# A change to a kernel

A Trainium2 kernel in raw Bass for eight cores. Each change is traced through the code before it is run; then its result is given, and at the end why.

## The inputs

From the reference program:

~~~python
D_MODEL = 1024
BATCH = 1
SEQ = 2048
DEPTH = 1
CONV_WIDTH = D_MODEL
CONV_K = 3
MLA_HEADS = 8
QK_NOPE = 128
QK_ROPE = 64
V_HEAD = 128
Q_LORA = 384
KV_LORA = 256
MLA_WIDTH = MLA_HEADS * V_HEAD
ROPE_THETA = 10000.0
Q_BLOCK = 128
EPS = 1e-6
_SEGMENTS = [CONV_WIDTH, CONV_WIDTH, CONV_WIDTH, CONV_WIDTH,
             Q_LORA, KV_LORA, QK_ROPE, MLA_WIDTH,
             D_MODEL, D_MODEL]
N_IN = int(sum(_SEGMENTS))
SPLIT_POINTS = [int(v) for v in np.cumsum(_SEGMENTS)[:-1]]
kernel_name = "hybrid_conv_mla_gated_merge"
_drawn_inputs = setup_inputs
def setup_inputs(seed: int = 0) -> dict:
    key = jax.random.key(seed)
    ks = jax.random.split(key, 20)
    f32 = jnp.float32
    def w(k, shape, fan_in):
        return jax.random.normal(k, shape, f32) * (fan_in ** -0.5)
    def gain(k, shape):
        return 1.0 + 0.01 * jax.random.normal(k, shape, f32)
    x = jax.random.normal(ks[0], (BATCH, SEQ, D_MODEL), f32)
    c = jax.random.normal(ks[1], (BATCH, D_MODEL), f32)
    positions = jnp.broadcast_to(jnp.arange(SEQ, dtype=jnp.int32)[None, :], (BATCH, SEQ))
    return {
        "x": x,
        "c": c,
        "positions": positions,
        "w_ada": w(ks[2], (DEPTH, D_MODEL, 3 * D_MODEL), D_MODEL) * 0.1,
        "b_ada": 0.01 * jax.random.normal(ks[3], (DEPTH, 3 * D_MODEL), f32),
        "g_pre": gain(ks[4], (DEPTH, D_MODEL)),
        "w_in": w(ks[5], (DEPTH, D_MODEL, N_IN), D_MODEL),
        "conv_w": w(ks[6], (DEPTH, CONV_K, CONV_WIDTH), CONV_K),
        "w_conv_out": w(ks[7], (DEPTH, CONV_WIDTH, D_MODEL), CONV_WIDTH),
        "g_q": gain(ks[8], (DEPTH, Q_LORA)),
        "w_uq": w(ks[9], (DEPTH, Q_LORA, MLA_HEADS * (QK_NOPE + QK_ROPE)), Q_LORA),
        "g_kv": gain(ks[10], (DEPTH, KV_LORA)),
        "w_ukv": w(ks[11], (DEPTH, KV_LORA, MLA_HEADS * (QK_NOPE + V_HEAD)), KV_LORA),
        "w_mla_out": w(ks[12], (DEPTH, MLA_WIDTH, D_MODEL), MLA_WIDTH),
        "w_out": w(ks[13], (DEPTH, D_MODEL, D_MODEL), D_MODEL),
        "g_post": gain(ks[14], (DEPTH, D_MODEL)),
    }
def setup_inputs(seed=0):
    import zlib
    import numpy as np
    out = dict(_drawn_inputs(seed))
    spreads = {}
    factors = {'b_ada': 5.474,
     'g_pre': 8.0,
     'g_q': 22.993,
     'w_uq': 6.15,
     'g_kv': 24.445,
     'w_ukv': 3.416,
     'w_mla_out': 3.444,
     'g_post': 64.0}
    for name, (base, spread) in spreads.items():
        noise = np.random.default_rng([zlib.crc32(name.encode()), seed]).standard_normal(out[name].shape)
        drawn = base * np.exp(spread * noise) if base else spread * noise
        out[name] = __import__('jax').numpy.asarray(drawn.astype(out[name].dtype))
    for name, factor in factors.items():
        out[name] = (out[name] * factor).astype(out[name].dtype)
    return out
~~~

## The kernel

This version passes the check below. Parts that the changes do not touch are left out, as marked.

~~~python
from contextlib import ExitStack
import numpy as np
import concourse.bass as bass
from concourse import mybir
CORES = 8
P = 128
SEQ, D = 2048, 1024
KD = D // P
SB = SEQ // P
RUN = P // CORES
OWN = SB * RUN
TB = OWN // P
CONV_K = 3
# ... lines 14 to 17 left out
HEADS, NOPE, ROPE, VD = 8, 128, 64, 128
HALF = ROPE // 2
Q_LORA, KV_LORA = 384, 256
KQ, KL = Q_LORA // P, KV_LORA // P
# ... lines 22 to 26 left out
CH = 512
# ... lines 28 to 34 left out
C_BADA = 0
C_GPRE = C_BADA + 3 * KD
C_GQ = C_GPRE + KD
C_CONV = C_GQ + KQ
C_GPOST = C_CONV + CONV_K * KD
C_ROW = C_GPOST + KD
N_CST = C_ROW + 1
# ... lines 42 to 64 left out
GKV_IN, HMASK_IN, INVF_IN = (D, KV_LORA), (D + KV_LORA, HALO), (D + KV_LORA + HALO, HALF)
# ... lines 66 to 70 left out
    at = START_LOADS.index
# ... lines 72 to 80 left out
def _unit(kind, i, tile=None):
    if tile is not None and tile not in W_TILES:
        W_TILES.append(tile)
        TILES.append(tile)
    UNITS.append((kind, i, W_TILES.index(tile) if tile is not None else None))
def _behind(*work):
    EXTRA.setdefault(len(UNITS) - 1, []).append(work)
def _plan():
    for b in range(SB):
        _unit("kv", b, ("xt", b))
    w1 = 0
    for j in range(KQ):
        _unit("qlat", j, ("w1", w1))
        w1 += 1
    stat = 0
    for i in range(KD):
        for kind in "vcbz":
            _unit(kind, i, ("w1", w1))
            w1 += 1
            if (kind, i) == ("c", 1):
                _unit("qss", 0)
# ... lines 102 to 105 left out
                stat += 1
        if 1 <= i <= KL + 1:
            _unit("kvb", i - 1)
    for j in range(KD):
        _unit("ga", j, ("w1", w1 + j))
# ... lines 111 to 122 stand in the diff
        _behind("level", 2 * j, 2 * j + 2)
        if j in (5, 6):
            _unit("gg", j - 5)
        if j in (4, 6):
            _unit("kt", (j // 2 - 2, KL))
# ... lines 128 to 147 stand in the diff
            _behind("high", j // 3)
        if j in (4, 7):
            _behind("low", j // 3 - 1)
        if j in (1, 2, 4, 5, 7):
            first = {1: 4, 2: 6, 4: 8, 5: 10, 7: 12}[j]
            _behind("scale", first, first + 2)
        if j in (2, 3, 5, 6):
            _unit("kt", ((j - 2) // 3, (j - 2) % 3))
    for j in range(KD):
        _unit("zz", j, ("w1", w1 + j))
        if j == 0:
            _behind("scale", 14, 16)
        if j == 2:
            _behind("high", 3)
            _behind("low", 2)
        if j == 5:
# ... lines 164 to 174 stand in the diff
W_FINAL = len(W_TILES)
for _t in [("uv", i) for i in range(2)] + [("mo", i) for i in range(KD)] + [("wo", i) for i in range(KD)]:
    W_TILES.append(_t)
    TILES.append(_t)
UNIT_AT = {(kind, i): n for n, (kind, i, _) in enumerate(UNITS)}
# ... lines 180 to 187 left out
DEEP_TO = TILE_AT[("w1", KQ + 5 * KD + 2)]
# ... lines 189 to 197 left out
for _kind, _i, _ in UNITS:
    if _kind == "qr":
# ... lines 200 to 272 left out
def build(nc, xo, xtok, pos, cst, crow, gkv, invf, hmask, wada, xall, xt, w1, kvw, uq, qr, uk, uv, mo, wo, out):
    with ExitStack() as ctx:
# ... lines 275 to 278 left out
        def at(name, kib, shape, dt=F32):
            return nc.alloc_sbuf_tensor_at(name, [P] + list(shape), dt, offset=base + int(kib * 1024))
        ones = at("ones", 0, [P])
        ident = at("ident", 0.5, [P])
        ident_b = at("ident_b", 1, [P], BF16)
        mask_b = at("mask_b", 1.25, [P], BF16)
        consts = at("consts", 1.5, [N_CST])
        ada = at("ada", 1.8125, [3 * KD])
        a_col = at("a_col", 1.90625, [KD])
        g_col = at("g_col", 1.9375, [KD])
# ... lines 289 to 299 left out
        k_gain = at("k_gain", 2.59375, [KL])
# ... lines 301 to 308 left out
        R = 13.5625
# ... lines 310 to 320 left out
        x_own = at("x_own", R, [TB, D])
        o_fin = at("o_fin", R + 16, [TB, D])
        R += 28
        qn_hi = at("qn_hi", R, [KQ, OWN], F32R)
        qn_lo = at("qn_lo", R + 3, [KQ, OWN], F32R)
# ... lines 326 to 331 left out
        qd_hi = at("qd_hi", R, [HEADS, OWN], F32R)
        qd_lo = at("qd_lo", R + 8, [HEADS, OWN], F32R)
        o_lat = at("o_lat", R, [KL, HEADS, SB, RUN])
# ... lines 335 to 340 left out
        v_t = at("v_t", R + 18, [2, EXT])
        u_t = at("u_t", R + 20.25, [2, SB, RUN + PAD])
        cv_t = at("cv_t", R + 22.5, [2, OWN])
        y_t = at("y_t", R + 24.5, [2, OWN])
        m_a = at("m_a", R + 18, [KD, OWN])
# ... lines 346 to 353 stand in the diff
        R += 40
        k_rope = at("k_rope", R, [2, 4, P])
        rt = at("rt", R + 4, [4, 4, HALF])
        sg_t = at("sg_t", R + 4, [2, OWN])
        o_n = at("o_n", R, [4, KV_LORA])
# ... lines 359 to 375 left out
        q_sq = at("q_sq", R + 20, [KQ, OWN])
# ... lines 377 to 383 left out
        diag = at("diag", R + 28, [KD, P])
# ... lines 385 to 432 left out
        gate_done = sem("gate_done")
# ... lines 434 to 442 left out
        diag_ready = sem("diag_ready")
# ... lines 444 to 453 left out
        u_act = sem("u_act")
# ... lines 455 to 498 left out
        def bank(n):
            return psum[:, n % 8, :]
        def wait_free(eng, n):
            eng.wait_ge(p_free[n % 8], n // 8 + 1)
        def free(ins, n):
            ins.then_inc(p_free[n % 8], 1)
        def unit(*key):
            return UNIT_AT[key]
# ... lines 507 to 512 left out
        def w_buffer_free(eng, j):
# ... lines 514 to 520 left out
            elif f < 2:
                eng.wait_ge(f_full, (f + 1) * HEADS // 2)
            elif f < 2 + KD:
                eng.wait_ge(f_full, HEADS + f - 1)
# ... lines 525 to 544 left out
        def key_columns(k):
            half = 2 * D
# ... lines 547 to 551 left out
        def _(sp):
# ... lines 553 to 559 left out
            def load(s):
# ... lines 561 to 565 left out
                if RAW_BEFORE[s] is not None:
                    before = TILES[RAW_BEFORE[s]]
                    if before[0] == "gate":
                        sp.wait_ge(gate_done, before[1] + 1)
# ... lines 570 to 575 left out
            def load_rows():
                for row, (first, n) in ((gkv, GKV_IN), (hmask, HMASK_IN), (invf, INVF_IN)):
                    sp.dma_start(rows_in[0:1, first:first + n], row).then_inc(row_in, 16)
            def load_start(t):
# ... lines 580 to 582 left out
                elif kind == "kw":
                    for part in range(KL + 1):
                        _, part_i, width = latent_columns(part)
                        first = part_i.start + i * KD // 2 * width
# ... lines 587 to 594 left out
            for n, t in enumerate(START_LOADS):
                load_start(t)
                if n == 0:
                    sp.dma_start(consts[:], cst).then_inc(cst_in, 16)
                if n == 1:
                    load_rows()
            for s, t in enumerate(TILES):
# ... lines 602 to 607 left out
                if t == M_A_BEHIND:
                    for j in range(KD):
                        wait_free(sp, unit("ya", j))
                    sp.dma_start(m_a_d.ap(), m_a[:]).then_inc(ma_out, 16)
                if t == GATE_B_BEHIND:
                    for j in range(KD):
                        wait_free(sp, unit("gb", j))
# ... lines 615 to 625 left out
            for tb in range(TB):
# ... lines 627 to 629 left out
            sp.wait_ge(out_done, 16 * 2 * TB)
        def subtract(eng, out_, x, hi):
            return eng.tensor_tensor(out_, x, hi.bitcast(F32), ALU.subtract)
        def latents(heads, late):
            blocks = slice(OL_EARLY, SB) if late else slice(0, OL_EARLY)
            cols = slice(blocks.start * RUN, blocks.stop * RUN)
            return (o_lat[:, :, heads, blocks].rearrange("p a h b r -> p a h (b r)"),
                    ol_hi[:, :, heads, cols], ol_lo[:, :, heads, cols])
        def latents_low(eng, heads, part, signal):
            x, hi, lo = latents(heads, part == HEADS // 2)
            eng.wait_ge(ol_hi_r, part + 1)
            subtract(eng, lo, x, hi).then_inc(signal, 1)
        def two_heads(pair):
            return slice(2 * pair, 2 * pair + 2)
        @blk.gpsimd
        def _(pool):
            pool.memset(ones[:], 1.0).then_inc(ready, 1)
            pool.memset(ident[:], 0.0).then_inc(ready, 1)
            pool.memset(ident_b[:], 0.0).then_inc(ready, 1)
            pool.wait_ge(ready, 3)
            for m in (ident, ident_b):
# ... lines 651 to 654 left out
            def angles(step):
# ... lines 656 to 667 left out
                elif step > 1:
                    turn = (2048.0, 1.0)[(step - 2) // TURN_STEPS]
                    s = (step - 2) % TURN_STEPS
                    if s == 0:
                        ins = pool.tensor_scalar(turns[:], ang[:], float(1.0 / (2.0 * np.pi * turn)), ROUND,
                                                 ALU.mult, ALU.add)
# ... lines 674 to 680 left out
            def key_level():
                pool.wait_ge(st_step, 5)
                wait_free(pool, unit("kvb", KL))
# ... lines 684 to 689 left out
            def key_turn(g):
# ... lines 691 to 693 left out
                if g == 0:
                    pool.wait_ge(tab_sin, 4)
                    pool.wait_ge(qn_lo_r, KQ)
# ... lines 697 to 703 left out
                if g >= 2:
                    pool.wait_ge(p_full, unit("kt", (g - 2, KL)) + 1)
# ... lines 706 to 710 left out
            def h_low(k):
                pool.wait_ge(hhi_ready, k + 1)
                subtract(pool, h_lo[:, k, :], h_f[:, k, :], h_hi[:, k, :]).then_inc(hlo_ready, 1)
            for k in range(KD):
                h_low(k)
            for step in range(TAB_STEPS):
                pool.wait_ge(p_full, unit("v", 0) + step + 1)
# ... lines 718 to 722 left out
        def _(act):
            act.wait_ge(ready, 1)
            act.activation(o_t[:, 0, 3:4], ones[:, 0:1], ACT.Sqrt)
            for f in range(2):
                act.wait_ge(c_full, f + 1)
                act.activation(c_row[:, f * CH:(f + 1) * CH], psum[:, 5 + f, :], ACT.Copy).then_inc(c_ready, 1)
            def prepare(t):
# ... lines 730 to 733 left out
                elif t in W_AT:
# ... lines 735 to 737 left out
                    act.activation(w_split(j)[0][:, 0:tile_width(t)], x, ACT.Copy).then_inc(whi, 1)
# ... lines 739 to 748 left out
            def own_rows(half):
                act.wait_ge(xr_ready, 1 + half)
                act.wait_ge(col_step, KD + 2)
                for k in range(half * KD // 2, (half + 1) * KD // 2):
                    act.activation(h_f[:, k, :], h_f[:, k, :], ACT.Identity, bias=ada[:, k:k + 1],
                                   scale=a_col[:, k:k + 1]).then_inc(hf_ready, 1)
                    act.wait_ge(hf_ready, k + 1)
                    act.activation(h_hi[:, k, :], h_f[:, k, :], ACT.Copy).then_inc(hhi_ready, 1)
            for kind, i in START_LOADS:
                if kind == "xt" and i < FIRST:
                    act.wait_ge(x_in[i], 16)
                    act.activation(x_hi[i][:], x_raw[i][:], ACT.Copy).then_inc(x_hi_r, 1)
# ... lines 761 to 763 left out
            for row, (first, n) in ((half_mask, HMASK_IN), (inv_f, INVF_IN)):
                act.activation(row[:], psum[:, 7, first - D:first - D + n], ACT.Copy).then_inc(c_ready, 1)
            act.activation(k_gain[:], psum[:, 7, 0:KL], ACT.Copy).then_inc(c_ready, 1)
# ... lines 767 to 770 left out
            def y_high(i):
                act.wait_ge(y_ready, i + 1)
                act.activation(y_hi[:, i, :], y_t[:, i % 2, :], ACT.Copy).then_inc(yhi_r, 1)
            def key_extra(what, first=0, end=0):
# ... lines 775 to 783 left out
                elif what == "scale":
                    act.wait_ge(lt_step, 5)
                    for b in range(first, end):
                        act.activation(lat[:, b, :], lat[:, b, :], ACT.Copy, scale=kv_t[:, 2, b:b + 1]).then_inc(lat_n, 1)
                elif what == "high":
                    blocks = slice(4 * first, 4 * first + 4)
                    act.wait_ge(lat_n, 4 * first + 4)
                    act.activation(kn_hi[:, blocks, :], lat[:, blocks, :], ACT.Copy).then_inc(kn_hi_r, 1)
            place = START - 1
            for n, (kind, i, _) in enumerate(UNITS):
# ... lines 794 to 802 left out
                elif kind == "v":
# ... lines 804 to 807 left out
                    if i >= 2:
                        wait_free(act, unit("c", i - 2))
                    act.activation(v_t[:, i % 2, 0:OWN], bank(n)[:, 0:OWN], ACT.Copy).then_inc(u_act, 1)
                    if i == 3:
                        for k in range(KQ):
                            act.wait_ge(qn_f, k + 1)
                            act.activation(qn_hi[:, k, :], q_lat[:, k, :], ACT.Copy).then_inc(qn_hi_r, 1)
                elif kind == "c" and i == KD - 1:
                    act.wait_ge(tab_step, TAB_STEPS)
                    act.activation(s_half[:], ang[:], ACT.Sin, scale=0.5).then_inc(tab_sin, 1)
# ... lines 818 to 820 left out
                elif kind in ("z", "zz"):
                    act.wait_ge(p_full, n + 1)
                    if kind == "zz" and i < 2:
                        wait_free(act, unit("z", KD - 2 + i))
                        act.wait_ge(rotated, 2 * TB)
                    elif i >= 2:
                        wait_free(act, unit(kind, i - 2))
                    if kind == "z" and i >= 2:
                        act.wait_ge(y_ready, i - 1)
                    act.activation(sg_t[:, i % 2, :], bank(n)[:, 0:OWN], ACT.Sigmoid).then_inc(u_act, 1)
                elif kind in ("ga", "gb"):
# ... lines 832 to 840 left out
                    free(act.activation(dst[:, i, :], bank(n)[:, 0:OWN], ACT.Sigmoid), n)
                elif kind == "gg":
                    act.wait_ge(p_full, n + 1)
                    free(act.activation(gg[:, i * CH:(i + 1) * CH], bank(n), ACT.Copy), n)
                elif kind == "kvb":
                    cols, _, width = latent_columns(i)
                    act.wait_ge(p_full, n + 1)
                    free(act.activation(kv_bias[:, cols], bank(n)[:, 0:width], ACT.Copy), n)
                elif kind == "kv":
                    if i == 6:
                        for half in range(2):
                            rows = slice(half * KD // 2, (half + 1) * KD // 2)
                            act.wait_ge(xo_in[half], 16)
# ... lines 854 to 860 left out
                elif kind == "kt":
                    g, a = i
                    cols = slice(g * CH, (g + 1) * CH)
                    dst = kT_hi[:, a, cols] if a < KL else kr_hi[:, cols]
                    act.wait_ge(p_full, n + 1)
                    act.activation(dst, bank(n), ACT.Copy).then_inc(u_act, 1)
                elif kind == "q":
# ... lines 868 to 874 stand in the diff
                    dst = qr_s[:, 8 * tb:8 * tb + 8, 4 * half:4 * half + 4, :].rearrange("p b h r -> p h b r")
                    src = bank(n).rearrange("p (h b r) -> p h b r", h=4, b=8)
                    for h in range(4):
# ... lines 878 to 888 stand in the diff
            def exponentials(u, first, end):
                for b, c, s_bank, off, w in CHUNKS[u][first:end]:
                    if c == 0:
                        act.wait_ge(nm_ready, b + 1)
                    if off == 0 and u >= 2:
                        act.wait_ge(t_full, P_LAST[u - 2] + 1)
                    act.activation(probs[:, u % 2, off:off + w], psum[:, s_bank, 0:w], ACT.Exp,
                                   bias=neg_max[:, b:b + 1], scale=SCALE,
                                   accum_out=row_sum[:, b, c:c + 1]).then_inc(s_free[s_bank], 1)
            exponentials(0, 0, len(CHUNKS[0]))
            for what, u, i in STEPS:
                if what == "turn":
# ... lines 901 to 905 left out
                    act.activation(pt_hi[:, g % 3, 0:w], psum[:, 4 + k % 2, 0:w], ACT.Copy).then_inc(pt_hi_r, 1)
                    if len(A_UNITS[u]) == 1:
                        exponentials(u, i + EXP_AHEAD, i + EXP_AHEAD + 1)
                    if u == len(A_UNITS) - 1:
# ... lines 910 to 912 left out
                        for pair in OL_PAIRS[i]:
                            x, hi, _ = latents(two_heads(pair), False)
                            act.activation(hi, x, ACT.Copy).then_inc(ol_hi_r, 1)
# ... lines 916 to 931 left out
            act.activation(hi, x, ACT.Copy).then_inc(ol_hi_r, 1)
            for f in range(F_EARLY, 4):
                prepare(W_TILES[W_FINAL + f])
            for h in range(HEADS):
                act.wait_ge(f_free[h % 4], h // 4 + 1)
                act.activation(o_hi[:, h, :], o_g[:, h, :], ACT.Copy).then_inc(og_hi_r, 1)
            prepare(W_TILES[W_FINAL + 4])
            for n in range(KD):
                prepare(W_TILES[W_FINAL + RING_F + n])
                act.wait_ge(m_ready, n + 1)
                act.activation(m_hi[:, n, :], m_a2[:, n, :], ACT.Copy).then_inc(m_hi_r, 1)
# ... lines 943 to 955 left out
        def _(dve):
            def newton(r, root, mean, step, done):
# ... lines 958 to 963 left out
                dve.scalar_tensor_tensor(out=r, in0=root, scalar=1.5, in1=r, op0=ALU.add, op1=ALU.mult).then_inc(step, 1)
# ... lines 965 to 967 left out
            dve.tensor_scalar(mask_b[:], iota_f[:], consts[:, C_ROW:C_ROW + 1], MASKED, ALU.is_gt, ALU.mult).then_inc(ready, 1)
            def modulation(t, column):
                x = tile_in(dve, t)
                dve.scalar_tensor_tensor(out=x, in0=x, scalar=1.0, in1=c_row[:], op0=ALU.mult, op1=ALU.mult,
                                         accum_out=ada[:, column:column + 1])\
                   .then_inc(ada_done if t[0] == "ada" else gate_done, 1)
            def prepare(t):
# ... lines 975 to 977 left out
                elif t in W_AT:
# ... lines 979 to 982 left out
                    subtract(dve, lo[:, cols], raw_tile(TILE_AT[t])[:, cols], hi[:, cols]).then_inc(wlo, 1)
            dve.tensor_scalar(scale_b[:], consts[:, C_BADA + KD:C_BADA + 2 * KD], 1.0, None, ALU.add).then_inc(col_step, 1)
            dve.wait_ge(col_step, 1)
            def tree():
                for half in range(2):
                    rows = squares[:, half * KD // 2:(half + 1) * KD // 2, :]
                    dve.wait_ge(sq_ready, half + 1)
                    dve.tensor_tensor(rows[:, 0:2, :], rows[:, 0:2, :], rows[:, 2:4, :], ALU.add).then_inc(sqs_ready, 1)
                    dve.wait_ge(sqs_ready, 2 * half + 1)
                    dve.tensor_tensor(rows[:, 0, :], rows[:, 0, :], rows[:, 1, :], ALU.add).then_inc(sqs_ready, 1)
                dve.wait_ge(sqs_ready, 4)
                dve.tensor_tensor(squares[:, 0, :], squares[:, 0, :], squares[:, KD // 2, :], ALU.add).then_inc(sqs_ready, 1)
            def own_root():
                dve.wait_ge(ss_ready, 1)
                dve.tensor_scalar(r_o[:, 0, :], psum[:, R_BANK, 0:len(EXT_AT)], 1.0 / D, EPS, ALU.mult, ALU.add).then_inc(ro_step, 1)
# ... lines 998 to 1008 left out
            def shift(first, end):
                for k in range(first, end):
                    modulation(("ada", KD + k), k)
                if end == KD:
                    dve.wait_ge(ada_done, 2 * KD)
                    dve.tensor_tensor(ada[:, 0:KD], ada[:, 0:KD], consts[:, C_BADA:C_BADA + KD], ALU.add).then_inc(col_step, 1)
# ... lines 1015 to 1022 left out
            for kind, i in START_LOADS:
                if kind == "xt" and i < FIRST:
                    dve.wait_ge(x_hi_r, i + 1)
                    subtract(dve, x_low[i][:], x_raw[i][:], x_hi[i][:]).then_inc(x_lo_r, 1)
# ... lines 1027 to 1039 left out
            def y_low(i):
                dve.wait_ge(yhi_r, i + 1)
                subtract(dve, y_lo[:, i, :], y_t[:, i % 2, :], y_hi[:, i, :]).then_inc(ylo_r, 1)
            def key_extra(what, first=0, end=0):
                if what == "level":
                    for b in range(first, end):
                        dve.scalar_tensor_tensor(out=lat[:, b, :], in0=lat[:, b, :], scalar=r_tok[:, b:b + 1],
                                                 in1=kv_bias[:, 0:KV_LORA], op0=ALU.mult, op1=ALU.add).then_inc(lat_a, 1)
                elif what == "mean":
                    dve.wait_ge(lat_sq, SB)
                    dve.tensor_scalar(kv_t[:, 0, :], kv_ss[:], 1.0 / KV_LORA, EPS, ALU.mult, ALU.add).then_inc(lt_step, 1)
# ... lines 1051 to 1053 left out
                elif what == "low":
                    blocks = slice(4 * first, 4 * first + 4)
                    dve.wait_ge(kn_hi_r, first + 1)
                    dve.wait_ge(p_full, unit("kt", (first, KL - 1)) + 1)
                    subtract(dve, kn_lo[:, blocks, :], lat[:, blocks, :], kn_hi[:, blocks, :]).then_inc(kn_lo_r, 1)
            place = START - 1
            for n, (kind, i, _) in enumerate(UNITS):
# ... lines 1061 to 1066 left out
                if kind == "v":
# ... lines 1068 to 1078 left out
                    if i == 4:
                        for k in range(KQ):
                            dve.wait_ge(qn_hi_r, k + 1)
                            subtract(dve, qn_lo[:, k, :], q_lat[:, k, :], qn_hi[:, k, :]).then_inc(qn_lo_r, 1)
                    if i >= 2:
                        wait_free(dve, unit("c", i - 2))
                    dve.wait_ge(u_act, ACT_UNITS[n])
                    free(dve.tensor_tensor(v_t[:, i % 2, OWN:EXT], bank(n)[:, OWN:EXT], half_mask[:], ALU.mult), n)
                elif kind == "c":
                    dve.wait_ge(p_full, n + 1)
                    wait_free(dve, unit("v", i))
# ... lines 1090 to 1097 left out
                    for tap in range(CONV_K):
# ... lines 1099 to 1102 left out
                        else:
                            dve.wait_ge(cv_step, 3 * i + tap)
                            dve.scalar_tensor_tensor(out=cv, in0=u, scalar=w_tap, in1=cv, op0=ALU.mult,
                                                     op1=ALU.add).then_inc(cv_step, 1)
                elif kind == "b":
                    dve.wait_ge(p_full, n + 1)
                    dve.wait_ge(cv_step, 3 * i + 3)
                    free(dve.tensor_tensor(cv_t[:, i % 2, :], x, cv_t[:, i % 2, :], ALU.mult), n)
                    if i >= 1:
                        y_low(i - 1)
                elif kind == "z":
                    dve.wait_ge(u_act, ACT_UNITS[n])
                    if i >= 2:
                        dve.wait_ge(ylo_r, i - 1)
                    free(dve.tensor_tensor(y_t[:, i % 2, :], x, sg_t[:, i % 2, :], ALU.mult), n)
                    wait_free(dve, n)
                    wait_free(dve, unit("b", i))
# ... lines 1120 to 1124 left out
                elif kind == "ga" and i == 4:
                    dve.wait_ge(stat_done, SB)
                    dve.tensor_scalar(st_t[:, 0, :], x_ss[:], 1.0 / D, EPS, ALU.mult, ALU.add).then_inc(st_step, 1)
                elif kind == "ga" and i == 6:
                    dve.wait_ge(st_root, 1)
                    newton(r_tok[:], st_t[:, 1, :], st_t[:, 0, :], st_step, 1)
                    wait_free(dve, unit("kvb", KL))
                elif kind == "ga" and i == 1:
                    dve.wait_ge(tab_sin, 2)
                    dve.scalar_tensor_tensor(out=cos_t[:], in0=s_half[:], scalar=-2.0, in1=s_half[:],
                                             op0=ALU.mult, op1=ALU.mult).then_inc(tab_sin, 1)
# ... lines 1136 to 1152 stand in the diff
                elif kind == "zz":
                    dve.wait_ge(u_act, ACT_UNITS[n])
                    free(dve.tensor_tensor(zgate[:, i, :], x, sg_t[:, i % 2, :], ALU.mult), n)
                elif kind == "qss":
                    dve.wait_ge(p_full, n + 1)
                    free(dve.tensor_scalar(r_q[:, 0, :], x, 1.0 / Q_LORA, EPS, ALU.mult, ALU.add), n)
# ... lines 1159 to 1178 left out
                elif kind == "kt":
                    g, a = i
                    cols = slice(g * CH, (g + 1) * CH)
                    hi, lo = (kT_hi[:, a, cols], kT_lo[:, a, cols]) if a < KL else (kr_hi[:, cols], kr_lo[:, cols])
                    dve.wait_ge(u_act, ACT_UNITS[n])
# ... lines 1184 to 1190 stand in the diff
                    q2 = x.rearrange("p (h d) -> p h d", h=4)[:, :, HALF:ROPE]
                    c, s_ = (t[:, SB + tb, :].unsqueeze(1).to_broadcast([P, 4, HALF]) for t in (cos_t, sin_t))
                    dve.wait_ge(p_full, n + 1)
                    dve.wait_ge(rotated, ROTARY[i])
                    dve.tensor_tensor(rt[:, 0], q1, c, ALU.mult)
                    dve.tensor_tensor(rt[:, 1], q2, s_, ALU.mult)
                    dve.tensor_tensor(rt[:, 2], q1, s_, ALU.mult)
                    free(dve.tensor_tensor(rt[:, 3], q2, c, ALU.mult), n)
                    wait_free(dve, n)
                    if half:
                        dve.wait_ge(p_full, unit("qrt", (tb, 0)) + 1)
                    for d in range(2):
                        dve.tensor_tensor(q_rope[tb][:, :, d * ROPE:d * ROPE + HALF], rt[:, 0], rt[:, 1], ALU.subtract)
                        ins = dve.tensor_tensor(q_rope[tb][:, :, d * ROPE + HALF:(d + 1) * ROPE], rt[:, 2], rt[:, 3], ALU.add)
                    ins.then_inc(rotated, 1)
                elif kind == "qrt":
                    tb, half = i
                    dve.wait_ge(u_act, ACT_UNITS[n])
                    rows = slice(ROPE, P)
                    src = bank(n).rearrange("p (h b r) -> p h b r", h=4, b=8)
                    dst = qr_s[:, 8 * tb:8 * tb + 8, 4 * half:4 * half + 4, :].rearrange("p b h r -> p h b r")
                    for h in range(4):
# ... lines 1213 to 1222 stand in the diff
            maxima = [0]
            def row_maximum(u, i):
                b, c, s_bank, _, w = CHUNKS[u][i]
                dve.wait_ge(s_full, CHUNK_N[b, c] + 1)
# ... lines 1227 to 1238 left out
            def normalise(b):
# ... lines 1240 to 1242 left out
                dve.tensor_reduce(total[:, b:b + 1], row_sum[:, b, 0:b // 4 + 1], AX.X, ALU.add).then_inc(iv_step, 1)
# ... lines 1244 to 1251 left out
            for what, u, i in STEPS:
                if what == "scores":
                    row_maximum(u + 1, i)
                elif what == "turn":
# ... lines 1256 to 1258 left out
                    subtract(dve, pt_lo[:, g % 3, 0:w], psum[:, 4 + k % 2, 0:w], pt_hi[:, g % 3, 0:w]).then_inc(t_free[k % 2], 1)
# ... lines 1260 to 1266 left out
            def gated_low(h):
                dve.wait_ge(og_hi_r, h + 1)
                subtract(dve, o_lo[:, h, :], o_g[:, h, :], o_hi[:, h, :]).then_inc(og_lo_r, 1)
# ... lines 1270 to 1284 left out
            def merged_low(n):
                dve.wait_ge(m_hi_r, n + 1)
                subtract(dve, m_lo[:, n, :], m_a2[:, n, :], m_hi[:, n, :]).then_inc(m_lo_r, 1)
            for n in range(KD):
                prepare(W_TILES[W_FINAL + RING_F + n])
                dve.wait_ge(f_full, HEADS + n + 1)
                dve.wait_ge(og_lo_r, HEADS)
# ... lines 1292 to 1295 left out
                dve.tensor_tensor(m_a2[:, n, :], m_a2[:, n, :], e_t[:, n, :], ALU.add).then_inc(m_ready, 1)
# ... lines 1297 to 1302 left out
            for tb in range(TB):
                st = lambda n: o_t[:, tb, n:n + 1]
                def gained(f):
                    half = slice(f * CH, (f + 1) * CH)
                    dve.wait_ge(o_sq_r, 2 * tb + f + 1)
                    dve.tensor_tensor(o_fin[:, tb, half], psum[:, 2 * tb + f, :], gg[:, half], ALU.mult).then_inc(o_gained, 1)
                dve.wait_ge(o_sq_r, 2 * tb + 1)
                dve.tensor_scalar(st(0), o_ss[:, tb, 0:1], 1.0 / D, EPS, ALU.mult, ALU.add).then_inc(o_step, 1)
# ... lines 1311 to 1313 left out
                dve.scalar_tensor_tensor(out=st(0), in0=o_ss[:, tb, 1:2], scalar=1.0 / D, in1=st(0), op0=ALU.mult,
                                         op1=ALU.add).then_inc(o_step, 1)
# ... lines 1316 to 1319 left out
                for f in range(2):
                    half = slice(f * CH, (f + 1) * CH)
                    dve.scalar_tensor_tensor(out=o_fin[:, tb, half], in0=o_fin[:, tb, half], scalar=st(2),
                                             in1=x_own[:, tb, half], op0=ALU.mult, op1=ALU.add).then_inc(o_done, 1)
        @blk.tensor
        def _(pe):
            def passes(out_, a, b, start, stop):
                pe.matmul(out_, a[0], b[1], start=start, stop=False)
                pe.matmul(out_, a[1], b[0], start=False, stop=False)
                return pe.matmul(out_, a[0], b[0], start=False, stop=stop)
# ... lines 1330 to 1334 left out
            for a in range(KL):
                first = GKV_IN[0] + a * P
                pe.matmul(psum[:, 7, a:a + 1], rows_in[0:1, first:first + P], ones[0:1, 0:1], start=True, stop=True,
                          skip_group_check=True)
            first = HMASK_IN[0]
# ... lines 1340 to 1357 left out
            def columns(pair, k, n=P):
                return tuple(x[:, k * n:(k + 1) * n] for x in pair)
# ... lines 1360 to 1366 left out
            for n, (kind, i, j) in enumerate(UNITS):
# ... lines 1368 to 1395 left out
                elif kind == "qss":
                    for k in range(KQ):
                        wait_free(pe, unit("qlat", k))
                        ins = pe.matmul(o[:, 0:OWN], ones[:], q_sq[:, k, :], start=k == 0, stop=k == KQ - 1)
                elif kind == "gg":
                    pe.wait_ge(diag_ready, 3)
                    for k in range(4):
                        ins = pe.matmul(o[:, k * P:(k + 1) * P], ones[:], diag[:, 4 * i + k, :], start=True, stop=True,
# ... lines 1404 to 1411 left out
                elif kind == "kv":
                    for k in range(KD):
                        ins = passes(o[:, 0:KVW], columns(w, k), (kw_hi[:, k, :], kw_lo[:, k, :]), k == 0, k == KD - 1)
                elif kind == "kt":
                    g, a = i
                    if a < KL:
                        pe.wait_ge(lat_n, 4 * g + 4)
                    else:
                        pe.wait_ge(key_turned, g + 1)
                    for b in range(4):
                        src = lat[:, 4 * g + b, a * P:(a + 1) * P] if a < KL else k_rope[:, g % 2, b, :]
                        ins = pe.transpose(o[:, b * P:(b + 1) * P], src, ident[:])
# ... lines 1424 to 1432 stand in the diff
                    for k in range(KQ):
                        ins = passes(o[:, 0:OWN], (qn_hi[:, k, toks], qn_lo[:, k, toks]), columns(w, k, 256), k == 0,
                                     k == KQ - 1)
                elif kind == "qrt":
                    tb, half = i
                    pe.wait_ge(rotated, ROTARY[i] + 1)
# ... lines 1439 to 1447 stand in the diff
            pe.wait_ge(kn_lo_r, SB // 4)
            for what, u, i in STEPS:
                if what == "scores":
                    b, c, s_bank, _, w = CHUNKS[u + 1][i]
                    cols = slice(c * CH, c * CH + w)
                    o = psum[:, s_bank, 0:w]
                    use = BANK_USE[b, c][1]
# ... lines 1455 to 1461 stand in the diff
                    ins = pe.matmul(o, qr_s[:, b].rearrange("p h r -> p (h r)"), kr_hi[:, cols], start=False, stop=not last)
                    if last:
                        if b == 0:
                            pe.wait_ge(ready, 7)
                        ins = pe.matmul(o[:, w - P:w], ident_b[:], mask_b[:], start=False, stop=True)
                    ins.then_inc(s_full, 1)
                elif what == "turn":
# ... lines 1469 to 1471 left out
                    for m, (b, key, off) in enumerate(GROUPS[u][i]):
# ... lines 1473 to 1475 left out
                        ins = pe.transpose(psum[:, 4 + k % 2, m * P:(m + 1) * P], probs[:, u % 2, off:off + P], ident[:])
                    ins.then_inc(t_full, 1)
                elif what == "sum":
# ... lines 1479 to 1481 left out
                    for m, (b, key, _) in enumerate(keys):
                        if key == 0 and b >= 2:
                            pe.wait_ge(acc_free, b - 1)
                        ins = passes(psum[:, 6 + b % 2, 0:KV_LORA],
# ... lines 1486 to 1501 left out
            for h in range(HEADS):
                j = W_FINAL + h // 4
                split_ready(j)
                if h in (0, HEADS // 2):
                    pe.wait_ge(ol_lo_r, HEADS // 2 + 1 + h // (HEADS // 2))
# ... lines 1507 to 1576 left out
        "uq": tiles(heads_q[:, :, :NOPE].reshape(Q_LORA, HEADS * NOPE)).reshape(4, 2, P, Q_LORA)
# ... lines 1578 to 1589 left out
        at = _np.concatenate([own, _np.maximum(halo, 0)])
# ... lines 1591 to 1608 left out
    got = _np.stack([_np.asarray(r.results[core]["out"]).reshape(SB, RUN, D) for core in range(CORES)], axis=1)
    return got.reshape(1, SEQ, D)
~~~

## The check

Each version is built for the chip and then run in the instruction-level simulator with its race detector on. The run must end, and the outputs must be finite and agree with the reference within bounds. A version can fail by a data race, a semaphore race, a deadlock, NaN or inf, wrong values, a read of memory that it has not written, or a refusal by the build. The simulator fills memory that was never written with NaN and refuses most reads of bytes that still belong to an earlier tile. The race detector takes semaphore waits and drains, with what follows from them, as order. Queue order serves between TensorE's matmuls and transposes, except in the row-tile case below; on another engine it does not order a compute instruction's write after an earlier compute instruction's read, whatever the distance. It also counts as data races, when nothing orders them, two engines on one PSUM bank and 32-partition quadrant, reads included; two matmuls from different row tiles of one tiling mode into one bank and quadrant; and two Pool instructions in which different Q7 cores both read or both write the same 16 partitions, the cores being counted from each operand's start partition. A wait on an engine's compute instruction covers its earlier compute instructions. Most reads of SBUF or PSUM bytes last written under another tensor's name are refused, padding included.

## Change 1, to the kernel above

~~~diff
--- before.py
+++ after.py
@@ -111,12 +111,11 @@
         if stat < SB:
             TILES.append(("stat", stat))
             stat += 1
-        if j in (1, 4):
+        if j in (1, 2, 4, 5):
+            _unit("qr", ((j - 1) % 3, j // 4), ("qr", j // 4))
+        if j in (3, 6):
             for tb in range(TB):
-                _unit("qr", (tb, j // 4), ("qr", j // 4))
-        if j in (2, 5):
-            for tb in range(TB):
-                _unit("qrt", (tb, j // 5))
+                _unit("qrt", (tb, j // 6))
     w1 += KD
     for j in range(KD):
         _unit("ya", j, ("w1", w1 + j))
@@ -128,20 +127,18 @@
         if j >= 1:
             _behind("square", 2 * j - 2, 2 * j)
     w1 += KD
-    for h in range(HEADS):
-        _unit("q", h, ("uq", h // 2))
-        if h == 0:
+    for pair in range(HEADS // 2):
+        _unit("q", pair, ("uq", pair))
+        if pair == 0:
             _behind("square", SB - 2, SB)
-        if h == 2:
+        if pair == 1:
             _behind("mean")
-        if h == 4:
+        if pair == 2:
             _behind("root")
-        if h == 5:
-            _behind("scale", 0, 2)
-        if h == 7:
-            _behind("scale", 2, 4)
-        if h in (1, 6):
-            _unit("kt", (2 + h // 6, KL))
+        if pair == 3:
+            _behind("scale", 0, 4)
+        if pair in (0, 2):
+            _unit("kt", (2 + pair // 2, KL))
     for j in range(KD):
         _unit("gb", j, ("w1", w1 + KD + j))
         if j in (0, 3, 6):
@@ -164,11 +161,10 @@
             _behind("low", 3)
         if j in (0, 1, 3, 4):
             _unit("kt", (2 + j // 3, j % 3))
-    half = HEADS // 2
-    for first in (0, half):
+    for first in (0, HEADS // 4):
         for a in range(KL):
-            for h in range(first, first + half):
-                _unit("qt", (h, a), ("uk", h // 4))
+            for pair in range(first, first + HEADS // 4):
+                _unit("qt", (pair, a), ("uk", pair // 2))
 _plan()
 M_A_BEHIND, GATE_B_BEHIND = ("w1", KQ + 7 * KD + 1), ("w1", KQ + 6 * KD + 5)
 POS_BEHIND = ("w1", 8)
@@ -346,8 +342,8 @@
         gate_b = at("gate_b", R + 18, [KD, OWN])
         c_row = at("c_row", R + 28, [D])
         q_rope0 = at("q_rope0", R + 26.5, [4, P])
-        qt_hi = at("qt_hi", R, [KL, SB, HEADS, RUN], F32R)
-        qt_lo = at("qt_lo", R + 16, [KL, SB, HEADS, RUN], F32R)
+        qt_hi = at("qt_hi", R, [KL, HEADS, OWN], F32R)
+        qt_lo = at("qt_lo", R + 16, [KL, HEADS, OWN], F32R)
         qr_s = at("qr_s", R + 32, [SB, HEADS, RUN], F32R)
         f_hi = at("f_hi", R, [RING_F, 1024], F32R)
         f_lo = at("f_lo", R + 20, [RING_F, 1024], F32R)
@@ -868,7 +864,7 @@
                     act.wait_ge(p_full, n + 1)
                     if i == 0:
                         act.wait_ge(wlo, DEEP_LAST - FIRST + 1)
-                    act.activation(qd_hi[:, i, :], bank(n)[:, 0:OWN], ACT.Copy).then_inc(u_act, 1)
+                    act.activation(qd_hi[:, two_heads(i), :], bank(n).rearrange("p (h t) -> p h t", h=2), ACT.Copy).then_inc(u_act, 1)
                 elif kind == "qrt":
                     tb, half = i
                     act.wait_ge(p_full, n + 1)
@@ -878,11 +874,11 @@
                         ins = act.activation(dst[:, h], src[:, h], ACT.Copy)
                     ins.then_inc(u_act, 1)
                 elif kind == "qt":
-                    h, a = i
+                    pair, a = i
                     act.wait_ge(p_full, n + 1)
                     if i == (0, 0):
                         act.wait_ge(gb_out, 16)
-                    act.activation(qt_hi[:, a, :, h, :], bank(n)[:, 0:OWN].rearrange("p (b r) -> p b r", r=RUN),
+                    act.activation(qt_hi[:, a, two_heads(pair), :], bank(n).rearrange("p (h t) -> p h t", h=2),
                                    ACT.Copy, scale=k_gain[:, a:a + 1]).then_inc(u_act, 1)
                 for work in EXTRA.get(n, []):
                     key_extra(*work)
@@ -1136,17 +1132,16 @@
                     dve.wait_ge(tab_sin, 3)
                     dve.tensor_scalar(cos_t[:], cos_t[:], 1.0, None, ALU.add).then_inc(tab_sin, 1)
                     dve.wait_ge(tab_sin, 4)
+                    dve.wait_ge(gate_done, KD)
+                    dve.tensor_tensor(g_col[:], ada[:, 2 * KD:], consts[:, C_BADA + 2 * KD:C_BADA + 3 * KD],
+                                      ALU.add).then_inc(diag_ready, 1)
+                    dve.wait_ge(diag_ready, 1)
+                    dve.tensor_tensor(g_col[:], g_col[:], consts[:, C_GPOST:C_GPOST + KD], ALU.mult).then_inc(diag_ready, 1)
+                    dve.wait_ge(diag_ready, 2)
+                    for k in range(KD):
+                        ins = dve.tensor_scalar(diag[:, k, :], ident[:], g_col[:, k:k + 1], None, ALU.mult)
+                    ins.then_inc(diag_ready, 1)
                 elif kind == "ya":
-                    if i == 3:
-                        dve.wait_ge(gate_done, KD)
-                        dve.tensor_tensor(g_col[:], ada[:, 2 * KD:], consts[:, C_BADA + 2 * KD:C_BADA + 3 * KD],
-                                          ALU.add).then_inc(diag_ready, 1)
-                        dve.wait_ge(diag_ready, 1)
-                        dve.tensor_tensor(g_col[:], g_col[:], consts[:, C_GPOST:C_GPOST + KD], ALU.mult).then_inc(diag_ready, 1)
-                        dve.wait_ge(diag_ready, 2)
-                        for k in range(KD):
-                            ins = dve.tensor_scalar(diag[:, k, :], ident[:], g_col[:, k:k + 1], None, ALU.mult)
-                        ins.then_inc(diag_ready, 1)
                     dve.wait_ge(p_full, n + 1)
                     wait_free(dve, unit("ga", i))
                     free(dve.tensor_tensor(m_a[:, i, :], x, gate_a[:, i, :], ALU.mult), n)
@@ -1184,7 +1179,8 @@
                     free(subtract(dve, lo, bank(n), hi), n)
                 elif kind == "q":
                     dve.wait_ge(u_act, ACT_UNITS[n])
-                    free(subtract(dve, qd_lo[:, i, :], x, qd_hi[:, i, :]), n)
+                    free(subtract(dve, qd_lo[:, two_heads(i), :], bank(n).rearrange("p (h t) -> p h t", h=2),
+                                  qd_hi[:, two_heads(i), :]), n)
                 elif kind == "qr":
                     tb, half = i
                     q1 = x.rearrange("p (h d) -> p h d", h=4)[:, :, 0:HALF]
@@ -1213,10 +1209,11 @@
                         ins = subtract(dve, dst[rows, h], src[rows, h], dst[rows, h])
                     free(ins, n)
                 elif kind == "qt":
-                    h, a = i
+                    pair, a = i
                     dve.wait_ge(u_act, ACT_UNITS[n])
-                    free(dve.scalar_tensor_tensor(out=qt_lo[:, a, :, h, :], in0=x.rearrange("p (b r) -> p b r", r=RUN),
-                                                  scalar=k_gain[:, a:a + 1], in1=qt_hi[:, a, :, h, :].bitcast(F32),
+                    free(dve.scalar_tensor_tensor(out=qt_lo[:, a, two_heads(pair), :], in0=bank(n).rearrange("p (h t) -> p h t", h=2),
+                                                  scalar=k_gain[:, a:a + 1],
+                                                  in1=qt_hi[:, a, two_heads(pair), :].bitcast(F32),
                                                   op0=ALU.mult, op1=ALU.subtract), n)
                 for work in EXTRA.get(n, []):
                     key_extra(*work)
@@ -1424,9 +1421,10 @@
                 elif kind == "q":
                     if i == 0:
                         pe.wait_ge(qn_lo_r, KQ)
-                    for k in range(KQ):
-                        c = KQ * (i % 2) + k
-                        ins = passes(o[:, 0:OWN], columns(w, c), (qn_hi[:, k, :], qn_lo[:, k, :]), k == 0, k == KQ - 1)
+                    for half in range(2):
+                        for k in range(KQ):
+                            ins = passes(o[:, half * OWN:(half + 1) * OWN], columns(w, KQ * half + k),
+                                         (qn_hi[:, k, :], qn_lo[:, k, :]), k == 0, k == KQ - 1)
                 elif kind == "qr":
                     tb, _ = i
                     toks = slice(tb * P, (tb + 1) * P)
@@ -1439,9 +1437,12 @@
                     for h in range(4):
                         ins = pe.transpose(o[:, h * P:(h + 1) * P], q_rope[tb][:, h, :], ident[:])
                 elif kind == "qt":
-                    h, a = i
-                    wait_free(pe, unit("q", h))
-                    ins = passes(o[:, 0:OWN], columns(w, KL * (h % 4) + a), (qd_hi[:, h, :], qd_lo[:, h, :]), True, True)
+                    pair, a = i
+                    wait_free(pe, unit("q", pair))
+                    for half in range(2):
+                        h = 2 * pair + half
+                        ins = passes(o[:, half * OWN:(half + 1) * OWN], columns(w, KL * (h % 4) + a),
+                                     (qd_hi[:, h, :], qd_lo[:, h, :]), True, True)
                 ins.then_inc(p_full, 1)
             for n in range(N_UNITS - 8, N_UNITS):
                 wait_free(pe, n)
@@ -1455,7 +1456,7 @@
                     if use >= 1:
                         pe.wait_ge(s_free[s_bank], use)
                     for a in range(KL):
-                        passes(o, (qt_hi[:, a, b].rearrange("p h r -> p (h r)"), qt_lo[:, a, b].rearrange("p h r -> p (h r)")),
+                        passes(o, (qt_hi[:, a, :, b * RUN:(b + 1) * RUN], qt_lo[:, a, :, b * RUN:(b + 1) * RUN]),
                                (kT_hi[:, a, cols], kT_lo[:, a, cols]), a == 0, False)
                     pe.matmul(o, qr_s[:, b].rearrange("p h r -> p (h r)"), kr_lo[:, cols], start=False, stop=False)
                     last = c == b // 4
~~~

### Trace

1. Hunks in order.
 - `_plan`, ga loop: qr units at j = 1, 2, 4, 5 and qrt at j = 3, 6, instead of two each at 1, 4 and 2, 5.
 - `_plan`, q loop: four pair units; "square", "mean", "root", "scale" and two kt units re-placed.
 - `_plan`, qt loop: eight pair units instead of 16.
 - `qt_hi`, `qt_lo`: shape [KL, SB, HEADS, RUN] becomes [KL, HEADS, OWN].
 - ACT q and qt: 512-column copies into `qd_hi`, `qt_hi`.
 - DVE: the `g_col`/`diag` block moves from ya 3 to ga 1.
 - DVE q and qt: 512-column subtract and scalar_tensor_tensor.
 - PE q and qt: two 256-column groups in one bank.
 - PE scores: stationary slices `qt_hi[:, a, :, b * RUN:(b + 1) * RUN]`.

2. qr indices. `((j - 1) % 3, j // 4)` gives j=1: (0,0); j=2: (1,0); j=4: (0,1); j=5: (1,1). qrt uses `j // 6`: j=3 gives (0,0),(1,0); j=6 gives (0,1),(1,1). All eight keys exist once. The tile ("qr", 0) still enters at j=1 and ("qr", 1) at j=4, so the tile order is unchanged.

3. Can the spread qr units deadlock or corrupt `rt` and `q_rope`? DVE at qr (0,1) waits `p_full, unit("qrt", (tb, 0)) + 1`. That unit is at ga 3, before ga 4, and needs `rotated` from qr (0,0) and (1,0) only. `rt` is rewritten after `dve.wait_ge(rotated, ROTARY[i])`; the loop `if _kind == "qr"` walks UNITS, so the table follows the new order, its body being left out. `rotated` ends at 4, which is `2 * TB` at zz. `rt` shares R+4 with `sg_t`, whose last z read is covered by `wait_free(dve, n)` in the z branch. Closed.

4. q loop. Tiles ("uq", pair) for pair 0..3 match `h // 2`. PE: half 0 takes columns 0..2 of the tile, half 1 columns 3..5, the same as `KQ * (i % 2) + k`. The output is 2 x 256 fp32 = 512 columns, one 2 KiB bank. Does the second group's start harm the first? The Trainium skill's PSUM page says that `first_mm` clears bits over the bank, not data. The first group has already issued its `stop` pass, so nothing accumulates into it later. Closed.

5. q evacuation. `bank(n).rearrange("p (h t) -> p h t", h=2)` is [128, 2, 256], equal to `qd_hi[:, two_heads(i), :]`. `two_heads` is defined before the engine blocks that use it. One `u_act` increment and one `free` per unit remain. DVE reads one PSUM operand and one SBUF operand, legal. DVE subtracts after `u_act`, so the two engines do not share the bank at once. PE qt waits `wait_free(pe, unit("q", pair))`, which covers `qd_lo` and, through `u_act`, `qd_hi`.

6. Extras. "square" ends behind pair 0, "mean" behind pair 1 waits `lat_sq, SB`, "root" is behind pair 2, "scale" 0..4 behind pair 3 waits `lt_step, 5`. gb 0 then does "high" 0, needing `lat_n` 4, already produced; gb 1 continues at block 4. kt (2,KL) follows pair 0 and needs `key_turned` 3; key_turn(2) waits kt (0,KL) at ya 4. kt (3,KL) follows pair 2, and key_turn(3) waits kt (1,KL) at ya 6. All are earlier units, so no cycle in the printed waits.

7. Unit count falls by 4 + 8 = 12. Banks come from n % 8 and waits from n // 8 + 1, with one free per unit, so the shift of banks carries through; PE waits for the last eight by `N_UNITS - 8`.

8. qt. Pairs 0,1 use ("uk", 0), 2,3 use ("uk", 1); column `KL * (h % 4) + a` holds for h = 2*pair + half. First unit (0,0), middle (1,1), last (3,1): `qt_hi[:, 1, 6:8, :]`. Sizes: 2 x 8 x 256 x 4 = 16 KiB, as before, so `qt_lo` at R+16 still ends at R+32. `gate_b` at R+18 to R+26 is under `qt_lo`; the first ACT unit waits `gb_out` 16 and DVE waits that unit's `u_act`. Closed. In DVE qt all operands are [128, 2, 256].

9. Moved diag block. Does `gate_done` reach KD by ga 1, or does DVE wait for its own later work? The printed ga, ya, q and gb loops append no gate tile, so gate tiles lie earlier or in lines left out. A second clue: `c_row` spans R+28 to R+32 and `q_rope0` R+26.5 to R+28.5. `modulation` reads `c_row`, and qr (0,0), right after ga 1, already wrote `q_rope0` before this change. The gate products must therefore precede it on DVE. The exact prepare lines are left out, but a self-wait is unlikely. `diag_ready` counts 1, 2, 3 are unchanged and gg waits 3 at ya 5.

10. Is `diag`'s memory free at ga 1? It takes 8 x 128 x 4 = 4 KiB at R+28. `k_rope` ends at R+4, `rt` and `sg_t` at R+6, `q_sq` runs R+20 to R+23; none meets it. Other occupants are in left-out lines, so this stays a residual risk. The block also sits after `dve.wait_ge(tab_sin, 4)`, when the sine temporaries are consumed.

11. Scores. The slice is [128, 8, 16] with steps 256 and 1: 128 columns in (h, r) order, as `qr_s[:, b]` gives. Its later dims step along the partition only, and dim 0 steps one row, which the SBUF page allows. A two-dim stationary pattern fits the 4-D operand; the builder's own shape check is not printed.

12. Later reuse. `f_hi` and `f_lo` overlay R to R+40. Block 15 now touches every 4 KiB of `qt_hi`. Could an early final weight overwrite it? Scores are issued for `CHUNKS[u + 1]` during unit u, so none remain in the last unit, and an exponential waits `nm_ready, b + 1`, after a block's maxima and so its scores. The `u == len(A_UNITS) - 1` branch lies behind that; its body is partly left out.

13. Weighing. No index, count or shape fault was found. The riskiest new accesses are the early `diag` write and the strided stationary read. For the first, the read of `ada` is ordered by `dve.wait_ge(gate_done, KD)` and supported by the `c_row` overlap, and the write sits after `dve.wait_ge(tab_sin, 4)`; the second matches the written layout in columns and order. The forecast is a pass, with doubt left to unseen buffers at R+28 and the early final weights.

Verdict before the run: it passes the check (chance of passing: 75 in 100).

### Result

The version was refused by the build.

~~~text
AssertionError: matmul: the stationary operand (lhsT) lowers to [[4096, 128], [256, 8], [1, 16]], which must be a [K, M] pattern with exactly one free dimension (got 3 dims including the partition dim); slice or rearrange lhsT so its free dims merge (the compiler back end: "RHS AP can only have one free dimension")
  line 1608, in kernel: build(nc, out=out, **args)
  line 1321, in build: @blk.tensor
  line 1459, in _: passes(o, (qt_hi[:, a, :, b * RUN:(b + 1) * RUN], qt_lo[:, a, :, b * RUN:(b + 1) * RUN]),
  line 1324, in passes: pe.matmul(out_, a[0], b[1], start=start, stop=False)
~~~

## Trying a fix

Step 11 found the place: it left the builder's shape check open. The message's [[4096, 128], [256, 8], [1, 16]] is one partition row of KL x HEADS x OWN = 4096, then 8 heads at step 256 and 16 rows at step 1. Since 256 is not 16, they cannot merge, and outside the DoubleRow modes a stationary operand may have only one free dimension. The new shape [KL, HEADS, OWN] of `qt_hi` and `qt_lo` set this off. Both pairs in the score passes have the slip; `qr_s` keeps [SB, HEADS, RUN] and merges. A repair can place the heads and rows of block b side by side. The old shape does so, and its read merges to 128 columns. The evacuation then scatters each 256-column half through a [16, 16] view. Doing it head by head keeps patterns that the passing kernel used, with one signal per pair unit. The pair matmuls and the 512-column q evacuation stay.

~~~diff
--- before.py
+++ after.py
@@ -343,6 +343,6 @@
         c_row = at("c_row", R + 28, [D])
         q_rope0 = at("q_rope0", R + 26.5, [4, P])
-        qt_hi = at("qt_hi", R, [KL, HEADS, OWN], F32R)
-        qt_lo = at("qt_lo", R + 16, [KL, HEADS, OWN], F32R)
+        qt_hi = at("qt_hi", R, [KL, SB, HEADS, RUN], F32R)
+        qt_lo = at("qt_lo", R + 16, [KL, SB, HEADS, RUN], F32R)
         qr_s = at("qr_s", R + 32, [SB, HEADS, RUN], F32R)
         f_hi = at("f_hi", R, [RING_F, 1024], F32R)
@@ -879,6 +879,9 @@
                     if i == (0, 0):
                         act.wait_ge(gb_out, 16)
-                    act.activation(qt_hi[:, a, two_heads(pair), :], bank(n).rearrange("p (h t) -> p h t", h=2),
-                                   ACT.Copy, scale=k_gain[:, a:a + 1]).then_inc(u_act, 1)
+                    for side in range(2):
+                        src = bank(n)[:, side * OWN:(side + 1) * OWN].rearrange("p (b r) -> p b r", r=RUN)
+                        ins = act.activation(qt_hi[:, a, :, 2 * pair + side, :], src,
+                                             ACT.Copy, scale=k_gain[:, a:a + 1])
+                    ins.then_inc(u_act, 1)
                 for work in EXTRA.get(n, []):
                     key_extra(*work)
@@ -1212,8 +1215,11 @@
                     pair, a = i
                     dve.wait_ge(u_act, ACT_UNITS[n])
-                    free(dve.scalar_tensor_tensor(out=qt_lo[:, a, two_heads(pair), :], in0=bank(n).rearrange("p (h t) -> p h t", h=2),
-                                                  scalar=k_gain[:, a:a + 1],
-                                                  in1=qt_hi[:, a, two_heads(pair), :].bitcast(F32),
-                                                  op0=ALU.mult, op1=ALU.subtract), n)
+                    for side in range(2):
+                        src = bank(n)[:, side * OWN:(side + 1) * OWN].rearrange("p (b r) -> p b r", r=RUN)
+                        ins = dve.scalar_tensor_tensor(out=qt_lo[:, a, :, 2 * pair + side, :], in0=src,
+                                                       scalar=k_gain[:, a:a + 1],
+                                                       in1=qt_hi[:, a, :, 2 * pair + side, :].bitcast(F32),
+                                                       op0=ALU.mult, op1=ALU.subtract)
+                    free(ins, n)
                 for work in EXTRA.get(n, []):
                     key_extra(*work)
@@ -1457,5 +1463,5 @@
                         pe.wait_ge(s_free[s_bank], use)
                     for a in range(KL):
-                        passes(o, (qt_hi[:, a, :, b * RUN:(b + 1) * RUN], qt_lo[:, a, :, b * RUN:(b + 1) * RUN]),
+                        passes(o, (qt_hi[:, a, b].rearrange("p h r -> p (h r)"), qt_lo[:, a, b].rearrange("p h r -> p (h r)")),
                                (kT_hi[:, a, cols], kT_lo[:, a, cols]), a == 0, False)
                     pe.matmul(o, qr_s[:, b].rearrange("p h r -> p (h r)"), kr_lo[:, cols], start=False, stop=False)
~~~

The stationary slice lowers to one free dimension of 128 elements again, and the space stays 16 KiB per tensor. Each qt unit still adds one to `u_act` and one to its bank's `p_free`, each on the second head's instruction, which covers the first. The refused build never reached the simulator, so a fault of the early `diag` write at R+28 or of the moved units may still show. That is the main doubt; a pass is likelier. Chance of passing: 72 in 100.

The patched version passed the check.

The pass confirms the cause: with each block's heads and rows side by side the build accepts the score operand, and the early `diag` write and the moved units also pass (the patched version was not run on a chip). It cures the fault. The text before the run says that both pairs in the score passes have the slip. Only the stationary pair, `qt_hi` with `qt_lo`, had it; `kT_hi` and `kT_lo` are the moving pair, and the change left them alone. The patch gives up part of the change: each qt unit is again evacuated in two 256-column halves on ACT and on DVE. That this split was needed, no run shows.

## Why change 1 failed

Outside the DoubleRow modes, a stationary operand of a matmul must have exactly one free dimension once its access pattern is merged; the builder's message states the rule. Before the change the order [KL, SB, HEADS, RUN] protected the score matmul, because a block's heads followed one another at a step of RUN.

No program exists, so nothing reaches a chip.

The trace in hindsight. Step 11 reached the faulting line and wrote the right steps, "[128, 8, 16] with steps 256 and 1", then closed it with "A two-dim stationary pattern fits the 4-D operand". That took the general 4-D layout of the SBUF page as the limit for a stationary operand, although that layout is how an operand is encoded and does not settle how many free dimensions the build accepts in a stationary operand. Step 11's own reserve, "the builder's own shape check is not printed", was the point at issue. Step 13 dropped it and counted the read as safe because it "matches the written layout in columns and order", which says nothing of that limit.

The printed code pointed the other way. The removed line merged `"p h r -> p (h r)"`, `qr_s[:, b]` in the same loop still does, and the weights pass through `columns`, a plain slice. The Trainium skill's TensorE page times the stationary load by its column count and states one step between columns for its fast weight load.

Step 13's "No index, count or shape fault was found" therefore misses a shape fault whose steps step 11 had already written out. The doubt in step 10 about `diag` is not borne out: the patched version keeps the early `diag` block and passes.

To carry over. When a change reorders a buffer that a matmul reads as its stationary operand, write out the slice's steps and check that its free dimensions merge into one; the general 4-D tensor pattern does not show that the operand is legal.
